# A change to a kernel

A Trainium2 kernel in raw Bass for eight cores. Each change is traced through the code before it is run; then its result is given, and at the end why.

## The inputs

From the reference program:

~~~python
D_MODEL = 1024
BATCH = 1
SEQ = 1024
DEPTH = 1
DEC_BATCH = 8
DEC_SEQ = 1
PAST_LEN = 8192
PAGE_SIZE = 128
MIX_WIDTH = D_MODEL
MLSTM_WIDTH = MIX_WIDTH // 2
N_MLSTM_HEADS = 4
MLSTM_HEAD_DIM = MLSTM_WIDTH // N_MLSTM_HEADS
POOL_WIDTH = MIX_WIDTH - MLSTM_WIDTH
POOL_WINDOWS = (2, 4, 8, 16)
N_POOL_GROUPS = len(POOL_WINDOWS)
POOL_GROUP_DIM = POOL_WIDTH // N_POOL_GROUPS
POOL_BUF = max(POOL_WINDOWS) - 1
D_FF = -(-8 * D_MODEL // (3 * 256)) * 256
CHUNK = 128
IN_COLS = 4 * MLSTM_WIDTH + 2 * N_MLSTM_HEADS + POOL_WIDTH
EPS = 1e-6
kernel_name = "hymba_mlstm_multiscale_pool_decoder_step"
_drawn_inputs = setup_inputs
def setup_inputs(seed: int = 0) -> dict:
    key = jax.random.key(seed)
    ks = jax.random.split(key, 20)
    H, dh = N_MLSTM_HEADS, MLSTM_HEAD_DIM
    nrm = jax.random.normal
    f32 = jnp.float32
    b_i = 0.1 * nrm(ks[6], (DEPTH, H), f32)
    b_f = 3.0 + 0.5 * nrm(ks[7], (DEPTH, H), f32)
    return {
        "x_prompt": nrm(ks[0], (BATCH, SEQ, D_MODEL), f32),
        "x_sample": nrm(ks[1], (DEC_BATCH, DEC_SEQ, D_MODEL), f32),
        "state_mlstm_C": 0.05 * nrm(ks[2], (DEPTH, DEC_BATCH, H, dh, dh), f32),
        "state_mlstm_n": 0.5 * nrm(ks[3], (DEPTH, DEC_BATCH, H, dh), f32),
        "state_mlstm_m": nrm(ks[4], (DEPTH, DEC_BATCH, H), f32),
        "state_pool_buf": nrm(ks[5], (DEPTH, DEC_BATCH, POOL_BUF, POOL_WIDTH), f32),
        "g_mix": 1.0 + 0.05 * nrm(ks[8], (DEPTH, D_MODEL), f32),
        "w_in": nrm(ks[9], (DEPTH, D_MODEL, IN_COLS), f32) * D_MODEL ** -0.5,
        "b_gate": jnp.concatenate([b_i, b_f], axis=-1),
        "g_head": 1.0 + 0.05 * nrm(ks[10], (DEPTH, MLSTM_WIDTH), f32),
        "w_pool": nrm(ks[11], (DEPTH, N_POOL_GROUPS, POOL_GROUP_DIM, POOL_GROUP_DIM), f32) * POOL_GROUP_DIM ** -0.5,
        "pool_scale": 1.0 + 0.1 * nrm(ks[12], (DEPTH, POOL_WIDTH), f32),
        "w_out": nrm(ks[13], (DEPTH, MIX_WIDTH, D_MODEL), f32) * MIX_WIDTH ** -0.5,
        "g_ffn": 1.0 + 0.05 * nrm(ks[14], (DEPTH, D_MODEL), f32),
        "w_gate": nrm(ks[15], (DEPTH, D_MODEL, D_FF), f32) * D_MODEL ** -0.5,
        "w_up": nrm(ks[16], (DEPTH, D_MODEL, D_FF), f32) * D_MODEL ** -0.5,
        "w_down": nrm(ks[17], (DEPTH, D_FF, D_MODEL), f32) * D_FF ** -0.5,
        "g_final": 1.0 + 0.05 * nrm(ks[18], (D_MODEL,), f32),
    }
def setup_inputs(seed=0):
    import zlib
    import numpy as np
    out = dict(_drawn_inputs(seed))
    spreads = {}
    factors = {'g_head': 3.222}
    for name, (base, spread) in spreads.items():
        noise = np.random.default_rng([zlib.crc32(name.encode()), seed]).standard_normal(out[name].shape)
        drawn = base * np.exp(spread * noise) if base else spread * noise
        out[name] = __import__('jax').numpy.asarray(drawn.astype(out[name].dtype))
    for name, factor in factors.items():
        out[name] = (out[name] * factor).astype(out[name].dtype)
    return out
~~~

## The kernel

This version passes the check below. Parts that the changes do not touch are left out, as marked.

~~~python
from contextlib import ExitStack
import numpy as np
import concourse.bass as bass
import concourse.mybir as mybir
F32 = mybir.dt.float32
F32R = mybir.dt.float32r
ACT = mybir.ActivationFunctionType
ALU = mybir.AluOpType
AX = mybir.AxisListType
NCORES = 8
P = 128
T, D = 1024, 1024
KT = D // P
H = G = 4
W = H * P
BUF = 15
# ... lines 17 to 22 stand in the diff
SAMPLE = N - 1
CHUNK = slice(0, P)
EPS = 1e-6
NEG = -1e30
KSCALE = float(P) ** -0.5
# ... lines 28 to 31 left out
    out, at = {}, 0
# ... lines 33 to 37 left out
CONST, NCONST = spans(CONST_COLS)
J_KV, J_Q = 0, KT
# ... lines 40 to 44 left out
J_DOWN = J_GU + 2 * FT
DOWN_PARTS = ((0, 8), (8, 16), (16, FT))
NCH = J_DOWN + len(DOWN_PARTS) * KT
K1 = 2
NRING = 8
NMORE = (4, 7, 5)
NSLOT = NRING + sum(NMORE)
J_MORE = J_Q + NRING
# ... lines 53 to 67 stand in the diff
    "dve_pool": "pool_mean*4 s_win*4 s_pool_mean pooled s_kv s_C",
# ... lines 69 to 76 left out
def trunk_program():
    nc = bass.Bass("TRN2", target_bir_lowering=False)
    def inp(name, shape):
        return nc.dram_tensor(name, shape, F32, kind="ExternalInput").ap()
    def outp(name, shape):
        return nc.dram_tensor(name, shape, F32, kind="ExternalOutput").ap()
    x_own_d = inp("x_own", [P, KT, E])
# ... lines 84 to 90 stand in the diff
    w_out_d = inp("w_out", [KT, P, KT, P])
    w_gu_d = inp("w_gu", [2 * FT, P, KT, P])
# ... lines 93 to 103 left out
    at = [base]
    def place(name, shape, dt=F32):
        size = 4
        for n in shape[1:]:
            size *= n
        t = nc.alloc_sbuf_tensor_at(name, shape, dt, offset=at[0])
        at[0] += size + (-size) % 32
        return t
    vecs = place("vecs_sb", [P, NVEC])
    consts = place("consts_sb", [P, NCONST])
    ones = place("ones", [P, P])
    eps = place("eps", [P, 1])
    half = place("half", [P, H])
    x_own = place("x_own_sb", [P, KT, E])
# ... lines 118 to 132 stand in the diff
    lf_total = place("lf_total", [P, H])
    e_hist = place("e_hist", [P, HT, H])
    e_peak = place("e_peak", [P, H])
    w_hist = place("w_hist", [P, HT, H])
    top = place("top", [H, 2])
    m_diag = place("m_diag", [H, H])
    gi = place("gi", [H, 2, N])
    gf = place("gf", [H, 2, N])
    fabs = place("fabs", [H, N])
    b_row = place("b_row_sb", [H, P])
    m_row = place("m_row", [H, P])
    ib_row = place("ib_row", [H, P])
    r_row = place("r_row", [H, P])
    em_row = place("em_row", [H, P])
    g_row = place("g_row", [H, P])
    cols = place("cols", [P, 2, H])
# ... lines 149 to 152 left out
    s_bc = place("s_bc", [P, 3, H])
# ... lines 154 to 161 stand in the diff
    xh_mov = [place(f"xh_mov{i}", [P, 2, KT, P], F32R) for i in range(3)]
    hist_end = at[0]
    k_hist = place("k_hist", [P, HT, W])
    v_hist = place("v_hist", [P, HT, H, P + 1])
    sq = place("sq", [P, KT * E])
    assert at[0] <= nc.sbuf_top, (at[0], nc.sbuf_top)
    at[0] = kv_at
# ... lines 169 to 171 left out
    wt = place("wt", [P, H, P])
    pt = place("pt", [P, H, P])
    qg = place("qg", [P, H, P])
    k_tok = place("k_tok", [P, H, P])
    v_tok = place("v_tok", [P, H, P + 1])
# ... lines 177 to 180 left out
    s_kv = place("s_kv", [P, H, P])
# ... lines 182 to 190 left out
    at[0] = own_at
    hid_f = place("hid_f", [P, 2, N])
    sig = place("sig", [P, 2, N])
    hid = place("hid", [P, FT, N])
# ... lines 195 to 201 stand in the diff
    y_out = place("y_out", [P, KT, N])
    more.append(place("more_2", [P, NMORE[2], KT * P]))
    assert at[0] <= nc.sbuf_top
    slots = [ring[:, i] for i in range(NRING)] + [m[:, i] for m, n in zip(more, NMORE) for i in range(n)]
# ... lines 206 to 208 left out
    def rows(name, first, n):
        return vecs[first:first + n, VEC[name]]
    ident = consts[:, CONST["ident"]]
    before = consts[:, CONST["before"]]
# ... lines 213 to 217 left out
    with ExitStack() as ctx:
        def sem(name):
            return ctx.enter_context(nc.semaphore(name))
        ps = ctx.enter_context(nc.psum_tensor("ps", [P, 8, 512], F32))
        ev, step_value = {}, {}
# ... lines 223 to 229 left out
        def at(name, nth=0):
            return ev[name], step_value[name][nth - 1]
        vecs_in, consts_in, x_own_in, wg_in, C_in = (sem(n) for n in ("vecs_in", "consts_in", "x_own_in", "wg_in", "C_in"))
        xh_in = [sem(f"xh_in{i}") for i in range(3)]
# ... lines 234 to 244 stand in the diff
        gate_done, gu_done, gu_norm, sig_done, gu_prod, hid_done = (sem(n) for n in (
# ... lines 246 to 264 left out
        def chunk_dims(j):
            if j == J_POOL:
                return G
            if j >= J_DOWN:
                a, b = DOWN_PARTS[(j - J_DOWN) % len(DOWN_PARTS)]
                return b - a
            return KT
        def slot(j):
            return j % NRING if j < J_MORE else (NRING + j - J_MORE) % NSLOT
        def fill(j):
            if j < J_MORE:
                return j // NRING + 1
            rounds, i = divmod(NRING + j - J_MORE, NSLOT)
            return rounds + (J_MORE // NRING if i < NRING else 1)
# ... lines 279 to 285 stand in the diff
            return UNIT_BANK[n]
        def unit_cols(n):
# ... lines 288 to 305 stand in the diff
        def _(sp):
# ... lines 307 to 389 left out
        def _(pool):
            pool.memset(eps[:], EPS).then_inc(ev["ones_set"], 1)
# ... lines 392 to 398 stand in the diff
                pool.tensor_tensor(xh_mov[j % 3][:, 1, ks], xh_raw[:, j % 3, ks], xh_mov[j % 3][:, 0, ks].bitcast(F32),
                                   ALU.subtract).then_inc(xh_lo, 1)
# ... lines 401 to 408 left out
            pool.wait_ge(*at("own_xn_hi"))
            pool.tensor_tensor(xn_mov[:, :, 1, :], own_f[:, :, C0:E], xn_mov[:, :, 0, :].bitcast(F32), ALU.subtract)\
# ... lines 411 to 421 stand in the diff
            pool.wait_ge(*at("s_bc"))
# ... lines 423 to 440 left out
            pool.tensor_tensor(s_col[:, 9, :], s_col[:, 8, :], half[:], ALU.pow).then_inc(ev["s_rstd"], 1)
        @block.scalar
# ... lines 443 to 455 stand in the diff
                act.wait_ge(first_in[j], 16)
                act.activation(xh_mov[j][:, 0, 0:K1], xh_raw[:, j, 0:K1], ACT.Copy).then_inc(ev["first_hi"], 1)
            def hist_square(j):
                act.wait_ge(xh_in[j % 3], 16 * (j // 3 + 1))
                if j:
                    act.wait_ge(xh_ssq, j)
# ... lines 462 to 479 stand in the diff
            first_hi(1)
            hi(1)
            hist_hi(0)
# ... lines 483 to 489 stand in the diff
            hi(3)
# ... lines 491 to 498 left out
            act.activation(own_rstd[:], ps[:, 7, 0:E], ACT.Sqrt, bias=eps[:], scale=1.0 / D).then_inc(ev["own_std"], 1)
            hi(7)
# ... lines 501 to 532 stand in the diff
            act.activation(gabs[:], gabs[:], ACT.Exp, scale=-1.0).then_inc(ev["f_exp"], 1)
# ... lines 534 to 537 left out
            act.wait_ge(*at("r_row"))
            act.activation(g_row[:], r_row[:], ACT.Exp, bias=top[:, 1:2]).then_inc(ev["g_row"], 1)
# ... lines 540 to 548 stand in the diff
            act.wait_ge(*at("h_out"))
# ... lines 550 to 575 left out
        def _(dve):
# ... lines 577 to 580 left out
            def along(col, n):
                p, k = col.shape
                return col.rearrange("p (k a) -> p k a", a=1).to_broadcast([p, k, n])
# ... lines 584 to 594 left out
            def hist_sum(j):
                dve.wait_ge(xh_sq, j + 1)
# ... lines 597 to 624 stand in the diff
                    ins = dve.scalar_tensor_tensor(out=s_acc[:], in0=raw_chunk(k), scalar=xs, in1=s_acc[:], op0=ALU.mult,
                                                   op1=ALU.add)
                ins.then_inc(s_added, 1)
# ... lines 628 to 631 left out
            dve.tensor_tensor(wg_f[:], wg_raw[:], along(vec("g_mix"), 2 * H), ALU.mult).then_inc(ev["wg_scaled"], 1)
            lo(2)
# ... lines 634 to 641 stand in the diff
                              ALU.subtract).then_inc(ev["wg_lo"], 1)
            dve.wait_ge(*at("own_sq"))
            dve.tensor_reduce(own_rstd[:], sq_own.rearrange("p k t -> p t k"), AX.X, ALU.add).then_inc(ev["own_ssq"], 1)
# ... lines 645 to 647 left out
            dve.wait_ge(*at("own_std"))
# ... lines 649 to 695 stand in the diff
            dve.tensor_scalar(gf[:, 0, :], gf[:, 0, :], 0.0, None, ALU.min).then_inc(ev["row_min"], 1)
            dve.wait_ge(*at("row_min"))
            dve.wait_ge(*at("row_ln"))
            dve.tensor_tensor(gf[:, 0, :], gf[:, 0, :], fabs[:], ALU.subtract).then_inc(ev["row_lf"], 1)
            dve.wait_ge(*at("f_min"))
            dve.wait_ge(*at("f_ln"))
            dve.tensor_tensor(lf[:], lf[:], gabs[:], ALU.subtract).then_inc(ev["hist_lf"], 1)
            dve.wait_ge(*at("hist_lf"))
            dve.tensor_reduce(lf_total[:], lf[:].rearrange("p j h -> p h j"), AX.X, ALU.add).then_inc(ev["lf_sum"], 1)
            dve.wait_ge(*at("row_lf"))
            dve.tensor_tensor_scan(b_row[:], ones[0:H, :], f_own, 0.0, ALU.mult, ALU.add).then_inc(ev["b_scan"], 1)
            dve.wait_ge(*at("b_scan"))
            dve.tensor_tensor(ib_row[:], i_own, b_row[:], ALU.subtract).then_inc(ev["ib_row"], 1)
# ... lines 709 to 711 left out
            dve.tensor_copy(top[:, 1:2], ps[0:H, 6, TOTAL_COL:TOTAL_COL + 1]).then_inc(ev["hist_total"], 1)
            dve.wait_ge(*at("hist_e"))
            dve.tensor_reduce(e_peak[:], e_hist[:].rearrange("p j h -> p h j"), AX.X, ALU.max).then_inc(ev["e_max"], 1)
            dve.wait_ge(*at("e_turned"))
            dve.tensor_reduce(top[:, 0:1], ps[0:H, 6, 0:P], AX.X, ALU.max).then_inc(ev["e_top"], 1)
            dve.wait_ge(*at("e_top"))
            dve.wait_ge(*at("hist_total"))
            dve.tensor_tensor(top[:, 1:2], top[:, 1:2], top[:, 0:1], ALU.max).then_inc(ev["m_start"], 1)
            dve.wait_ge(*at("m_start"))
            dve.tensor_scalar(m_diag[:], ident[0:H, 0:H], top[:, 1:2], None, ALU.mult).then_inc(ev["m_diag"], 1)
            dve.tensor_tensor_scan(m_row[:], f_own, i_own, top[:, 1:2], ALU.add, ALU.max).then_inc(ev["m_scan"], 1)
            dve.wait_ge(*at("m_spread"))
# ... lines 724 to 729 stand in the diff
            dve.tensor_tensor(s_row[:, 1:2], s_row[:, 0:1], s_i, ALU.max).then_inc(ev["s_m"], 1)
            dve.wait_ge(*at("s_m"))
# ... lines 732 to 756 stand in the diff
# ... lines 757 to 763 left out
# ... lines 764 to 770 stand in the diff
# ... lines 771 to 825 left out
# ... lines 826 to 832 stand in the diff
            dve.tensor_tensor(C_s[:], C_s[:], s_kv[:], ALU.add).then_inc(ev["s_C"], 1)
# ... lines 834 to 890 left out
        def _(pe):
# ... lines 892 to 896 left out
            def own_gates():
                pe.wait_ge(*at("own_xn_lo"))
                pe.wait_ge(*at("wg_lo"))
                out = ps[0:96 + H, 7, 0:2 * N].rearrange("q (a t) -> q a t", a=2)
                for k in range(KT):
                    ins = pe.matmul(out, wg_row[:, k, :], xn_mov[:, k], start=k == 0, stop=k == KT - 1)
                ins.then_inc(ev["gates_done"], 1)
            def unit_begin(n):
# ... lines 905 to 911 stand in the diff
                    pe.wait_ge(*at("k_by_tok"))
            def own_unit(n):
# ... lines 914 to 919 left out
                if n == U_Q:
                    pe.wait_ge(*at("own_hn"))
# ... lines 922 to 927 stand in the diff
                        first, last = begin and i == 0, end and i == len(ks) - 1
                        if j < 2 and k == 0:
                            pe.wait_ge(*at("first_hi", j + 1))
                        elif j == HT:
                            pe.wait_ge(*at("own_xn_lo"))
                        elif j < 2 and k == K1 or j >= 2 and first:
# ... lines 934 to 976 stand in the diff
                    ins = pe.matmul(out[:, h * P:(h + 1) * P], ident[0:n, h:h + 1].to_broadcast([n, P]), rows_,
                                    start=True, stop=True)
                return ins
# ... lines 980 to 982 left out
            kv_tokens((0, 1), range(0, OWN_NORM_AFTER), end=False)
# ... lines 984 to 1022 stand in the diff
            for d in range(1, HT):
                pe.matmul(ps[:, 6, d * H:HT * H], ones[:], lf[:, 0:HT - d, :].rearrange("p j h -> p (j h)"),
# ... lines 1025 to 1038 stand in the diff
                ins = pe.matmul(ps[:, 6, h:h + 1], s_acc[:, h * P:(h + 1) * P], ones[:, 0:1], start=True, stop=True)
# ... lines 1040 to 1048 stand in the diff
            pe.wait_ge(*at("em_row"))
# ... lines 1050 to 1066 left out
                                    start=j == 0, stop=j == HT - 1)
# ... lines 1068 to 1074 stand in the diff
            pe.wait_ge(unit_evac, U_U)
# ... lines 1076 to 1093 left out
            for h in range(H):
# ... lines 1095 to 1101 stand in the diff
            own_unit(U_O + 3)
# ... lines 1103 to 1183 left out
def kernel(x_prompt, x_sample, state_mlstm_C, state_mlstm_n, state_mlstm_m, state_pool_buf, g_mix, w_in, b_gate, g_head,
# ... lines 1185 to 1187 left out
        return np.asarray(a, dtype=np.float32)
# ... lines 1189 to 1193 left out
    w = arr(w_in)[0]
# ... lines 1195 to 1201 stand in the diff
        "w_out": tiles(w_out[0]),
# ... lines 1203 to 1205 left out
    bias = arr(b_gate)[0]
    b_row = np.zeros((P, 1), np.float32)
    b_row[0:H, 0], b_row[32:32 + H, 0] = bias[0:H], bias[H:]
    i = np.arange(P)
    ident = np.eye(P, dtype=np.float32)
    before = (i[:, None] < i[None, :]).astype(np.float32)
# ... lines 1212 to 1248 left out
    def tokens(c):
        return res[c]["y"].transpose(2, 1, 0).reshape(N, D)
# ... lines 1251 to 1262 left out
    return tuple(np.ascontiguousarray(a) for a in (
        y_prompt, y_sample, C_prompt, n_prompt, m_prompt, buf_prompt, C_sample, n_sample, m_sample, buf_sample))
~~~

## The check

Each version is built for the chip and then run in the instruction-level simulator with its race detector on. The run must end, and the outputs must be finite and agree with the reference within bounds. A version can fail by a data race, a semaphore race, a deadlock, NaN or inf, wrong values, a read of memory that it has not written, or a refusal by the build. The simulator fills memory that was never written with NaN and refuses most reads of bytes that still belong to an earlier tile.

## Change 1, to the kernel above

~~~diff
--- before.py
+++ after.py
@@ -17,6 +17,8 @@
 WINDOWS = (2, 4, 8, 16)
 FT = 2816 // P
 HT = T // P - 1
+KV = 2 * W + 2 * H
+VG = W // 2 + H
 E = BUF + P + 1
 N = P + 1
 C0 = E - N
@@ -53,15 +55,15 @@
 U_Q, U_U, U_O, U_POOL = 0, H, 2 * H, 3 * H
 UNITS = 4 * H
 STEPS = {
-    "pool_set": "ones_set*2 half_set rows_zeroed v_ones first_lo*2 ubuf_first own_xn_lo",
+    "pool_set": "ones_set*2 half_set rows_zeroed first_lo*2 ubuf_first own_xn_lo",
     "pool_second": "v_tok_one s_decayed win1 win2 win3 win4 h_rstd s_rstd",
-    "act_norm": "first_hi*2 wg_hi*3 own_sq own_std own_xn_hi",
+    "act_norm": "first_hi*2 wg_hi*2 own_sq own_std own_xn_hi hist_std",
     "act_gates": "gates_rows row_abs row_exp row_ln f_abs f_exp f_ln hist_w g_row em_row s_exp",
     "act_heads": "k_by_tok w_exp h_squared",
     "act_roots": "ffn_std y_std",
-    "dve_norm": "wg_scaled wg_lo*3 own_ssq own_rstd own_xn own_hn",
-    "dve_gates": "rows_out row_sum*2 g_sum*2 g_scaled g_bias g_all f_min row_min row_lf hist_lf lf_sum b_scan ib_row hist_e "
-                 "hist_total e_max e_top m_start m_diag m_scan e_rel r_row",
+    "dve_norm": "wg_scaled wg_lo*2 own_ssq own_rstd own_xn own_hn hist_rstd hist_coef std_out",
+    "dve_gates": "rows_out row_sum*2 g_scaled g_bias g_all f_min row_min row_lf hist_lf lf_sum b_scan ib_row hist_e "
+                 "hist_total e_max e_top m_start m_diag m_scan e_rel r_row hist_wr",
     "dve_decode_gates": "s_f s_m s_args*3 s_diag",
     "dve_chunk": "v_by_tok s_k_out k_by_channel cols_out s_bc state_before exponent gend_out q_scaled weighed wv_out",
     "dve_heads": "den_neg den_max den_inv h_out ubuf_last s_ki s_nf s_n s_nq h_ssq h_mean",
@@ -84,7 +86,7 @@
     x_hist_d = inp("x_hist", [HT, P, KT, P])
     vecs_d = inp("vecs", [P, NVEC])
     consts_d = inp("consts", [P, NCONST])
-    w_kv_d = inp("w_kv", [KT, P, 2 * W])
+    w_kv_d = inp("w_kv", [KT, P, KV])
     w_g_d = inp("w_g", [P, KT, 2 * H])
     w_quo_d = inp("w_quo", [3 * H, P, KT, P])
     w_pool_d = inp("w_pool", [P, G, P])
@@ -118,15 +120,17 @@
     hn = place("hn", [P, KT, E])
     wg_raw = nc.alloc_sbuf_tensor_at("wg_raw", [P, KT, 2 * H], F32, offset=at[0])
     wg_f = nc.alloc_sbuf_tensor_at("wg_f", [P, KT, 2 * H], F32, offset=at[0] + KT * 2 * H * 4)
+    own_f = nc.alloc_sbuf_tensor_at("own_f", [P, KT, E], F32, offset=at[0] + 2 * KT * 2 * H * 4)
+    own_f_end = at[0] + 2 * KT * 2 * H * 4 + KT * E * 4
     k_fm = place("k_fm", [P, H, N])
-    s_acc = place("s_acc", [P, 2 * W])
-    ring = place("ring", [P, NRING, KT * P])
-    wg = place("wg", [P, KT, 4 * H], F32R)
+    s_acc = place("s_acc", [P, KV])
+    assert own_f_end <= at[0]
+    ring = place("ring", [P, NRING, KV])
     wg_row = place("wg_row", [P, KT, 96 + H], F32R)
-    g_rows = place("g_rows", [4 * H, P])
     own_rows = place("own_rows", [96 + H, N])
     own_rstd = place("own_rstd", [P, E])
     hist_rstd = place("hist_rstd", [P, 3, HT])
+    w_rel = place("w_rel", [P, HT, H])
     ghist = place("ghist", [P, HT, 2 * H])
     gabs = place("gabs", [P, HT, H])
     lf = place("lf", [P, HT, H])
@@ -154,8 +158,8 @@
     s_col = place("s_col", [P, 12, H])
     ubuf = place("ubuf", [P, G, BUF + 1])
     kv_at = at[0]
-    kv_hi = place("kv_hi", [P, KT, 2 * W], F32R)
-    kv_lo = place("kv_lo", [P, KT, 2 * W], F32R)
+    kv_hi = place("kv_hi", [P, KT, KV], F32R)
+    kv_lo = place("kv_lo", [P, KT, KV], F32R)
     own_at = at[0]
     xn_mov = place("xn_mov", [P, KT, 2, N], F32R)
     xh_raw = place("xh_raw", [P, 3, KT, P])
@@ -195,7 +199,6 @@
     more.append(place("more_1", [P, NMORE[1], KT * P]))
     assert at[0] <= hist_end
     at[0] = hist_end
-    own_f = nc.alloc_sbuf_tensor_at("own_f", [P, KT, E], F32, offset=hist_end)
     sq2 = place("sq2", [P, KT, N])
     rstd2 = place("rstd2", [P, N])
     y_g = place("y_g", [P, KT, N])
@@ -234,11 +237,10 @@
         first_in = [sem(f"first_in{i}") for i in range(2)]
         ring_in = [sem(f"ring_in{i}") for i in range(NSLOT)]
         stored = sem("stored")
-        xh_hi, xh_lo, xh_sq, xh_ssq, xh_sum, xh_std, xh_rstd, xh_scale = (sem(n) for n in (
-            "xh_hi", "xh_lo", "xh_sq", "xh_ssq", "xh_sum", "xh_std", "xh_rstd", "xh_scale"))
+        xh_hi, xh_lo, xh_sq, xh_ssq, xh_sum = (sem(n) for n in ("xh_hi", "xh_lo", "xh_sq", "xh_ssq", "xh_sum"))
         w_hi, w_lo = sem("w_hi"), sem("w_lo")
-        kv_done, gates_hist, gates_out, gates_turned, k_evac, v_evac, wv_pool, wv_dve = (sem(n) for n in (
-            "kv_done", "gates_hist", "gates_out", "gates_turned", "k_evac", "v_evac", "wv_pool", "wv_dve"))
+        kv_done, g_evac, k_evac, v_evac, wv_pool, wv_dve = (sem(n) for n in (
+            "kv_done", "g_evac", "k_evac", "v_evac", "wv_pool", "wv_dve"))
         unit_done, s_added, unit_evac, o_evac, pool_evac = (sem(n) for n in (
             "unit_done", "s_added", "unit_evac", "o_evac", "pool_evac"))
         out_done, resid, x_gained, x_sq = (sem(n) for n in ("out_done", "resid", "x_gained", "x_sq"))
@@ -279,7 +281,14 @@
         def chunk_in(j):
             return ring_in[slot(j)], 16 * fill(j)
         def raw_chunk(j):
-            return slots[slot(j)][:, 0:chunk_dims(j) * P]
+            return slots[slot(j)][:, 0:KV if j < J_Q else chunk_dims(j) * P]
+        def own_values(t):
+            return t.rearrange("p (a c) -> p a c", a=2)[:, :, 0:W // 2]
+        def hist_bank(j):
+            return 3 * (j % 2)
+        def hist_vg(j):
+            b = hist_bank(j)
+            return ps[:, b + 1:b + 3, 0:VG]
         def weights(j):
             return raw_chunk(j).rearrange("p (k n) -> p k n", n=P)
         def unit_bank(n):
@@ -288,18 +297,20 @@
             return E if U_U <= n < U_O else N
         def own(n):
             return x_own[:, n, C0:E]
-        UNIT_BANK = (5,) + (3, 2) * (U_POOL // 2 - 1) + (3, 7, 4, 2, 3)
+        K_BANK, V_BANK, WORK_BANK = 3, 4, 2
+        UNIT_BANK = (5,) + (4, 3) * (U_POOL // 2 - 1) + (4, 7, 2, 3, 4)
         GU_BANK = (0, 2, 4)
-        OUT_BANK = (7, 4, 2, 3) * 2
+        OUT_BANK = (7, 2, 3, 4) * 2
         FIRST_MORE = {J_MORE: ((kv_done, HT + 1), (xh_sq, HT)), J_MORE + NMORE[0] + NMORE[1]: (at("outer_done"), (xh_ssq, HT))}
         WARM_UP = 11
         OWN_NORM_AFTER = 5
         GATES_AFTER = 4
-        KV_BREAKS = (5, 7)
+        SUMS_AFTER = 4
+        SUMS_IN = {2: (0,), 3: (1, 2), 4: (3,), 5: (4, 5), 6: (6,)}
+        OWN_BREAKS = (3, 5, 6)
         WV_POOL = (0, 1, 2)
         TOTAL_COL = 64
         SSQ_COL = 2 * N
-        GTOK_COL = 2 * P
         DOWN_BANK = (7, 0, 2, 3, 4, 5, 1, 7)
         block = ctx.enter_context(nc.Block())
         @block.sync
@@ -392,7 +403,6 @@
             pool.memset(ones[:], 1.0).then_inc(ev["ones_set"], 1)
             pool.memset(half[:], -0.5).then_inc(ev["half_set"], 1)
             pool.memset(wg_row[:].bitcast(F32), 0.0).then_inc(ev["rows_zeroed"], 1)
-            pool.memset(v_hist[:, :, :, P:P + 1], 1.0).then_inc(ev["v_ones"], 1)
             def hist_lo(j):
                 pool.wait_ge(xh_hi, j + 1)
                 ks = slice(K1 if j < 2 else 0, KT)
@@ -411,11 +421,12 @@
                 .then_inc(ev["own_xn_lo"], 1)
             for j in range(3, HT):
                 hist_lo(j)
-            pool.wait_ge(*at("hist_w"))
+            pool.wait_ge(*at("hist_wr"))
+            pool.wait_ge(*at("std_out"))
             for j in WV_POOL:
                 pool.wait_ge(v_evac, j + 1)
                 pool.tensor_tensor(v_hist[:, j], v_hist[:, j],
-                                   w_hist[:, j, :].rearrange("p (h a) -> p h a", a=1).to_broadcast([P, H, P + 1]),
+                                   w_rel[:, j, :].rearrange("p (h a) -> p h a", a=1).to_broadcast([P, H, P + 1]),
                                    ALU.mult).then_inc(wv_pool, 1)
             pool.wait_ge(kv_done, HT + 1)
             pool.memset(v_tok[:, :, P:P + 1], 1.0).then_inc(ev["v_tok_one"], 1)
@@ -443,13 +454,12 @@
         def _(act):
             def hi(j):
                 act.wait_ge(*chunk_in(j))
-                for cols_ in (slice(0, W), slice(W, 2 * W)) if j == 0 else (slice(0, 2 * W),):
+                for cols_ in (slice(0, W), slice(W, KV)) if j == 0 else (slice(0, KV),):
                     act.activation(kv_hi[:, j, cols_], raw_chunk(j)[:, cols_], ACT.Copy, scale=vec("g_mix", j)).then_inc(w_hi, 1)
             def hist_hi(j):
                 act.wait_ge(xh_in[j % 3], 16 * (j // 3 + 1))
                 if j >= 3:
                     act.wait_ge(kv_done, j - 2)
-                    act.wait_ge(gates_hist, j - 2)
                 ks = slice(K1 if j < 2 else 0, KT)
                 act.activation(xh_mov[j % 3][:, 0, ks], xh_raw[:, j % 3, ks], ACT.Copy).then_inc(xh_hi, 1)
             def first_hi(j):
@@ -462,18 +472,9 @@
                 else:
                     act.wait_ge(*at("own_ssq"))
                 act.activation(sq_h, xh_raw[:, j % 3], ACT.Square).then_inc(xh_sq, 1)
-            def hist_root(j):
-                act.wait_ge(xh_sum, j + 1)
-                act.activation(hist_rstd[:, 0, j:j + 1], ps[:, 7, SSQ_COL + j:SSQ_COL + j + 1], ACT.Sqrt, bias=eps[:], scale=1.0 / D)\
-                   .then_inc(xh_std, 1)
             def hist_keys(j):
                 act.wait_ge(kv_done, j + 1)
-                act.wait_ge(xh_scale, j + 1)
-                if j == 0:
-                    act.wait_ge(*at("own_hn"))
-                    act.wait_ge(*at("own_xn_lo"))
-                act.activation(k_hist[:, j], ps[:, 2 * (j % 3), :], ACT.Copy, scale=hist_rstd[:, 2, j:j + 1])\
-                   .then_inc(k_evac, 1)
+                act.activation(k_hist[:, j], ps[:, hist_bank(j), :], ACT.Copy).then_inc(k_evac, 1)
             first_hi(0)
             act.wait_ge(vecs_in, 16)
             hi(0)
@@ -483,7 +484,6 @@
             hist_hi(1)
             hi(2)
             act.wait_ge(*at("wg_scaled"))
-            act.activation(wg[:, :, 0:2 * H], wg_f[:], ACT.Copy).then_inc(ev["wg_hi"], 1)
             act.wait_ge(*at("rows_zeroed"))
             act.activation(wg_row[:, :, 0:H], wg_f[:, :, 0:H], ACT.Copy).then_inc(ev["wg_hi"], 1)
             act.activation(wg_row[:, :, 32:32 + H], wg_f[:, :, H:2 * H], ACT.Copy).then_inc(ev["wg_hi"], 1)
@@ -501,32 +501,37 @@
             hist_square(0)
             act.wait_ge(*at("own_xn"))
             act.activation(xn_mov[:, :, 0, :], own_f[:, :, C0:E], ACT.Copy).then_inc(ev["own_xn_hi"], 1)
-            for j in range(1, 3):
-                hist_square(j)
-            hist_root(0)
+            hist_keys(0)
+            hist_keys(1)
             hist_hi(3)
-            hist_keys(0)
-            hist_root(1)
-            hist_keys(1)
-            for j in range(3, HT):
-                hist_square(j)
-                hist_root(j - 1)
-                if j + 1 < HT:
-                    hist_hi(j + 1)
-                hist_keys(j - 1)
-                if j == GATES_AFTER + 1:
-                    act.wait_ge(*at("rows_out"))
-                    act.activation(gi[:, 0, :], own_rows[0:H], ACT.Identity, bias=rows("b_row", 0, H))
-                    act.activation(gf[:, 0, :], own_rows[32:32 + H], ACT.Identity, bias=rows("b_row", 32, H))
-                    act.activation(gi[:, 1, :], own_rows[64:64 + H], ACT.Copy)
-                    act.activation(gf[:, 1, :], own_rows[96:96 + H], ACT.Copy).then_inc(ev["gates_rows"], 1)
-            hist_root(HT - 1)
+            hist_square(1)
+            hist_square(2)
+            hist_hi(4)
+            hist_square(3)
+            hist_keys(2)
+            hist_hi(5)
+            hist_square(4)
+            hist_keys(3)
+            hist_hi(6)
+            hist_square(5)
+            hist_square(6)
+            hist_keys(4)
+            act.wait_ge(*at("rows_out"))
+            act.activation(gi[:, 0, :], own_rows[0:H], ACT.Identity, bias=rows("b_row", 0, H))
+            act.activation(gf[:, 0, :], own_rows[32:32 + H], ACT.Identity, bias=rows("b_row", 32, H))
+            act.activation(gi[:, 1, :], own_rows[64:64 + H], ACT.Copy)
+            act.activation(gf[:, 1, :], own_rows[96:96 + H], ACT.Copy).then_inc(ev["gates_rows"], 1)
+            hist_keys(5)
+            act.wait_ge(xh_sum, HT)
+            act.activation(hist_rstd[:, 0, :], ps[:, 7, SSQ_COL:SSQ_COL + HT], ACT.Sqrt, bias=eps[:], scale=1.0 / D)\
+               .then_inc(ev["hist_std"], 1)
             act.wait_ge(*at("row_sum"))
             act.activation(fabs[:], gf[:, 0, :], ACT.Abs).then_inc(ev["row_abs"], 1)
             act.wait_ge(*at("row_abs"))
             act.activation(fabs[:], fabs[:], ACT.Exp, scale=-1.0).then_inc(ev["row_exp"], 1)
             act.wait_ge(*at("row_exp"))
             act.activation(fabs[:], fabs[:], ACT.Ln, bias=ones[0:H, 0:1]).then_inc(ev["row_ln"], 1)
+            hist_keys(HT - 1)
             act.wait_ge(*at("g_all"))
             act.activation(gabs[:], ghist[:, :, H:2 * H], ACT.Abs).then_inc(ev["f_abs"], 1)
             act.wait_ge(*at("f_abs"))
@@ -540,9 +545,8 @@
             act.activation(em_row[:], m_row[:], ACT.Exp, scale=-1.0).then_inc(ev["em_row"], 1)
             act.wait_ge(*at("s_args"))
             act.activation(s_row[:, 2:5], s_row[:, 2:5], ACT.Exp).then_inc(ev["s_exp"], 1)
-            hist_keys(HT - 1)
             act.wait_ge(kv_done, HT + 1)
-            act.activation(k_tok[:], ps[:, 2 * (HT % 3), :].rearrange("p (h t) -> p h t", h=H), ACT.Copy, scale=KSCALE)\
+            act.activation(k_tok[:], ps[:, K_BANK, :].rearrange("p (h t) -> p h t", h=H), ACT.Copy, scale=KSCALE)\
                .then_inc(ev["k_by_tok"], 1)
             act.wait_ge(*at("exponent"))
             act.activation(wt[:], wt[:], ACT.Exp).then_inc(ev["w_exp"], 1)
@@ -597,28 +601,18 @@
                 if j >= 2:
                     dve.wait_ge(xh_sum, j - 1)
                 dve.tensor_reduce(hist_ssq[:, j % 2, :], sq_h.rearrange("p k t -> p t k"), AX.X, ALU.add).then_inc(xh_ssq, 1)
-            def gates_evac(j):
-                dve.wait_ge(gates_hist, j + 1)
-                if j:
-                    dve.wait_ge(gates_turned, j)
-                dve.tensor_reduce(g_rows[:], ps[0:4 * H, 6, 0:2 * P].rearrange("q (a t) -> q t a", a=2), AX.X, ALU.add)\
-                   .then_inc(gates_out, 1)
-            def hist_scale(j):
-                dve.wait_ge(xh_std, j + 1)
-                dve.reciprocal(hist_rstd[:, 1, j:j + 1], hist_rstd[:, 0, j:j + 1]).then_inc(xh_rstd, 1)
-                dve.wait_ge(xh_rstd, j + 1)
-                dve.tensor_scalar(hist_rstd[:, 2, j:j + 1], hist_rstd[:, 1, j:j + 1], KSCALE, None, ALU.mult)\
-                   .then_inc(xh_scale, 1)
+            def hist_gates(j):
+                dve.wait_ge(kv_done, j + 1)
+                dve.tensor_copy(ghist[:, j, :].rearrange("p (a h) -> p a h", a=2), hist_vg(j)[:, :, W // 2:VG]).then_inc(g_evac, 1)
             def hist_values(j):
                 dve.wait_ge(kv_done, j + 1)
-                if j == 0:
-                    dve.wait_ge(*at("own_xn_lo"))
-                dve.tensor_scalar(v_hist[:, j, :, 0:P], ps[:, 2 * (j % 3) + 1, :].rearrange("p (h t) -> p h t", h=H),
-                                  hist_rstd[:, 1, j:j + 1], None, ALU.mult).then_inc(v_evac, 1)
+                dve.tensor_copy(v_hist[:, j, :, 0:P].rearrange("p (a h) t -> p a h t", a=2),
+                                hist_vg(j)[:, :, 0:W // 2].rearrange("p a (h t) -> p a h t", t=P)).then_inc(v_evac, 1)
             def sample_product(k):
                 xs = hn[:, k, E - 1:E]
                 if k == 0:
                     dve.wait_ge(*at("own_hn"))
+                    dve.wait_ge(*at("own_xn_lo"))
                     ins = dve.tensor_scalar(s_acc[:], raw_chunk(k), xs, None, ALU.mult)
                 else:
                     dve.wait_ge(s_added, k)
@@ -634,8 +628,6 @@
             lo(3)
             lo(4)
             dve.wait_ge(*at("wg_hi"))
-            dve.tensor_tensor(wg[:, :, 2 * H:4 * H], wg_f[:], wg[:, :, 0:2 * H].bitcast(F32), ALU.subtract)\
-               .then_inc(ev["wg_lo"], 1)
             dve.tensor_tensor(wg_row[:, :, 64:64 + H], wg_f[:, :, 0:H], wg_row[:, :, 0:H].bitcast(F32), ALU.subtract)\
                .then_inc(ev["wg_lo"], 1)
             dve.tensor_tensor(wg_row[:, :, 96:96 + H], wg_f[:, :, H:2 * H], wg_row[:, :, 32:32 + H].bitcast(F32),
@@ -649,47 +641,45 @@
             dve.reciprocal(own_rstd[:], own_rstd[:]).then_inc(ev["own_rstd"], 1)
             dve.wait_ge(*at("own_rstd"))
             dve.tensor_tensor(own_f[:], x_own[:], across(own_rstd[:], KT), ALU.mult).then_inc(ev["own_xn"], 1)
-            hist_sum(0)
             dve.wait_ge(*at("own_xn"))
             dve.tensor_tensor(hn[:], own_f[:], along(vec("g_mix"), E), ALU.mult).then_inc(ev["own_hn"], 1)
+            hist_sum(0)
+            for j in range(2):
+                hist_gates(j)
+                hist_values(j)
             hist_sum(1)
-            gates_evac(0)
             hist_sum(2)
-            hist_scale(0)
-            hist_values(0)
-            gates_evac(1)
-            hist_scale(1)
-            hist_values(1)
+            for k in range(2):
+                sample_product(k)
             for j in range(3, HT):
-                hist_sum(j)
-                gates_evac(j - 1)
-                hist_scale(j - 1)
-                hist_values(j - 1)
-                for k in range(3 * (j - 3), min(3 * (j - 2), KT)):
-                    sample_product(k)
                 if j == GATES_AFTER + 1:
                     dve.wait_ge(*at("gates_done"))
                     dve.tensor_reduce(own_rows[:], ps[0:96 + H, 7, 0:2 * N].rearrange("q (a t) -> q t a", a=2), AX.X, ALU.add)\
                        .then_inc(ev["rows_out"], 1)
-            gates_evac(HT - 1)
-            hist_scale(HT - 1)
+                hist_sum(j)
+                hist_gates(j - 1)
+                hist_values(j - 1)
+                for k in range(2 * (j - 2), min(2 * (j - 1), KT)):
+                    sample_product(k)
             f_own, i_own = gf[:, 0, CHUNK], gi[:, 0, CHUNK]
             dve.wait_ge(*at("gates_rows"))
             dve.tensor_tensor(gi[:, 0, :], gi[:, 0, :], gi[:, 1, :], ALU.add).then_inc(ev["row_sum"], 1)
             dve.tensor_tensor(gf[:, 0, :], gf[:, 0, :], gf[:, 1, :], ALU.add).then_inc(ev["row_sum"], 1)
-            dve.wait_ge(gates_turned, HT)
+            dve.wait_ge(*at("hist_std"))
+            dve.reciprocal(hist_rstd[:, 1, :], hist_rstd[:, 0, :]).then_inc(ev["hist_rstd"], 1)
+            dve.wait_ge(*at("hist_rstd"))
+            dve.scalar_tensor_tensor(out=hist_rstd[:, 2, :], in0=hist_rstd[:, 1, :], scalar=KSCALE, in1=hist_rstd[:, 1, :],
+                                     op0=ALU.mult, op1=ALU.mult).then_inc(ev["hist_coef"], 1)
+            dve.tensor_copy(v_hist[:, :, :, P], along(hist_rstd[:, 0, :], H)).then_inc(ev["std_out"], 1)
+            hist_gates(HT - 1)
             dve.wait_ge(consts_in, 16)
-            g_ps = ps[:, 6, GTOK_COL:GTOK_COL + HT * 4 * H].rearrange("p (j q) -> p j q", j=HT)
-            dve.tensor_copy(ghist[:], g_ps[:, :, 0:2 * H]).then_inc(ev["g_sum"], 1)
-            dve.wait_ge(*at("g_sum", 1))
-            dve.tensor_tensor(ghist[:], ghist[:], g_ps[:, :, 2 * H:4 * H], ALU.add).then_inc(ev["g_sum"], 1)
-            dve.wait_ge(*at("g_sum"))
-            dve.wait_ge(xh_rstd, HT)
+            dve.wait_ge(g_evac, HT)
             dve.tensor_tensor(ghist[:], ghist[:], along(hist_rstd[:, 1, :], 2 * H), ALU.mult).then_inc(ev["g_scaled"], 1)
             dve.wait_ge(*at("g_scaled"))
             dve.tensor_tensor(ghist[:], ghist[:], across(vec("b_tok"), HT), ALU.add).then_inc(ev["g_bias"], 1)
             dve.wait_ge(*at("g_bias"))
             dve.tensor_tensor(ghist[:], ghist[:], pad, ALU.add).then_inc(ev["g_all"], 1)
+            hist_values(HT - 1)
             dve.wait_ge(*at("g_all"))
             dve.tensor_scalar(lf[:], ghist[:, :, H:2 * H], 0.0, None, ALU.min).then_inc(ev["f_min"], 1)
             dve.wait_ge(*at("row_abs"))
@@ -724,6 +714,9 @@
             dve.tensor_tensor(e_hist[:], e_hist[:], across(ps[:, 6, 0:H], HT), ALU.subtract).then_inc(ev["e_rel"], 1)
             dve.wait_ge(*at("m_scan"))
             dve.tensor_tensor(r_row[:], b_row[:], m_row[:], ALU.subtract).then_inc(ev["r_row"], 1)
+            dve.wait_ge(*at("hist_w"))
+            dve.wait_ge(*at("hist_coef"))
+            dve.tensor_tensor(w_rel[:], w_hist[:], along(hist_rstd[:, 2, :], H), ALU.mult).then_inc(ev["hist_wr"], 1)
             s_i, s_fg = gi[:, 0, SAMPLE:SAMPLE + 1], gf[:, 0, SAMPLE:SAMPLE + 1]
             dve.tensor_tensor(s_row[:, 0:1], s_fg, rows("m0", 0, H), ALU.add).then_inc(ev["s_f"], 1)
             dve.wait_ge(*at("s_f"))
@@ -732,25 +725,24 @@
             dve.tensor_tensor(s_row[:, 2:3], s_i, s_row[:, 1:2], ALU.subtract).then_inc(ev["s_args"], 1)
             dve.tensor_tensor(s_row[:, 3:4], s_row[:, 0:1], s_row[:, 1:2], ALU.subtract).then_inc(ev["s_args"], 1)
             dve.tensor_scalar(s_row[:, 4:5], s_row[:, 1:2], -1.0, None, ALU.mult).then_inc(ev["s_args"], 1)
-            hist_values(HT - 1)
-            dve.wait_ge(*at("hist_w"))
-            dve.wait_ge(*at("v_ones"))
+            dve.wait_ge(*at("std_out"))
+            dve.wait_ge(*at("hist_wr"))
             for j in range(HT):
                 if j not in WV_POOL:
                     dve.wait_ge(v_evac, j + 1)
-                    dve.tensor_tensor(v_hist[:, j], v_hist[:, j], along(w_hist[:, j, :], P + 1), ALU.mult)\
+                    dve.tensor_tensor(v_hist[:, j], v_hist[:, j], along(w_rel[:, j, :], P + 1), ALU.mult)\
                        .then_inc(wv_dve, 1)
             dve.wait_ge(*at("s_exp"))
             dve.tensor_tensor(s_diag[:], across(ident[0:H, 0:H], 3), along(s_row[:, 2:5], H), ALU.mult)\
                .then_inc(ev["s_diag"], 1)
             dve.wait_ge(kv_done, HT + 1)
-            dve.tensor_copy(v_tok[:, :, 0:P], ps[:, 2 * (HT % 3) + 1, :].rearrange("p (h t) -> p h t", h=H))\
+            dve.tensor_copy(v_tok[:, :, 0:P], ps[:, V_BANK, :].rearrange("p (h t) -> p h t", h=H))\
                .then_inc(ev["v_by_tok"], 1)
             dve.wait_ge(*at("s_k_sum"))
             dve.tensor_scalar(k_fm[:, :, SAMPLE], ps[:, 6, 0:H], KSCALE, None, ALU.mult).then_inc(ev["s_k_out"], 1)
             unit(U_Q)
             dve.wait_ge(*at("k_turned"))
-            dve.tensor_copy(k_fm[:, :, CHUNK], ps[:, 4, :].rearrange("p (h t) -> p h t", h=H)).then_inc(ev["k_by_channel"], 1)
+            dve.tensor_copy(k_fm[:, :, CHUNK], ps[:, WORK_BANK, :].rearrange("p (h t) -> p h t", h=H)).then_inc(ev["k_by_channel"], 1)
             unit(U_Q + 1)
             dve.wait_ge(*at("cols_turned"))
             dve.tensor_copy(cols[:].rearrange("p a h -> p (a h)"), ps[:, 6, 0:2 * H]).then_inc(ev["cols_out"], 1)
@@ -764,7 +756,7 @@
             dve.wait_ge(*at("r_spread"))
             dve.wait_ge(*at("cols_out"))
             for h in range(H):
-                ins = dve.scalar_tensor_tensor(out=wt[:, h, :], in0=ps[:, 4, h * P:(h + 1) * P], scalar=cols[:, 0, h:h + 1],
+                ins = dve.scalar_tensor_tensor(out=wt[:, h, :], in0=ps[:, WORK_BANK, h * P:(h + 1) * P], scalar=cols[:, 0, h:h + 1],
                                                in1=cap, op0=ALU.add, op1=ALU.min)
             ins.then_inc(ev["exponent"], 1)
             dve.wait_ge(*at("g_spread"))
@@ -826,7 +818,7 @@
             dve.wait_ge(*at("s_pool_mean"))
             dve.tensor_tensor(means[:], means[:], u_fm[:, :, C0:E], ALU.subtract).then_inc(ev["pooled"], 1)
             dve.wait_ge(*at("v_spread"))
-            dve.tensor_tensor(s_kv[:], ps[:, 4, :].rearrange("p (h t) -> p h t", h=H), along(s_col[:, 0, :], P), ALU.mult)\
+            dve.tensor_tensor(s_kv[:], ps[:, WORK_BANK, :].rearrange("p (h t) -> p h t", h=H), along(s_col[:, 0, :], P), ALU.mult)\
                .then_inc(ev["s_kv"], 1)
             dve.wait_ge(*at("s_kv"))
             dve.wait_ge(*at("s_decayed"))
@@ -905,7 +897,7 @@
                 if n >= 2:
                     pe.wait_ge(unit_evac, n - 1)
                 if n == U_Q:
-                    pe.wait_ge(v_evac, 6)
+                    pe.wait_ge(v_evac, HT - 1)
                 elif n == U_Q + 1:
                     pe.wait_ge(*at("v_by_tok"))
                 elif n == U_Q + 2:
@@ -922,6 +914,14 @@
                 plain(ps[:, unit_bank(n), 0:c], j, lambda k: hn[:, k, E - c:E], range(KT)).then_inc(unit_done, 1)
             def tokens(j, x, k):
                 return xn_mov[:, k, x, CHUNK] if j == HT else xh_mov[j % 3][:, x, k, :]
+            def kv_parts(j):
+                keys = lambda t: t[:, 0:W]
+                if j == HT:
+                    return ((ps[:, K_BANK, :], keys),
+                            (ps[:, V_BANK, :].rearrange("p (a c) -> p a c", a=2), lambda t: own_values(t[:, W:KV])))
+                b = hist_bank(j)
+                return ((ps[:, b, :], keys), (ps[:, b + 1, 0:VG], lambda t: t[:, W:W + VG]),
+                        (ps[:, b + 2, 0:VG], lambda t: t[:, W + VG:KV]))
             def kv_tokens(tiles, ks, begin=True, end=True):
                 for i, k in enumerate(ks):
                     for j in tiles:
@@ -934,43 +934,23 @@
                             pe.wait_ge(xh_lo, j + 1)
                         if j == 0 and k:
                             pe.wait_ge(w_hi, k + 2)
-                        if first:
-                            if j >= 3:
-                                pe.wait_ge(k_evac, j - 2)
-                                pe.wait_ge(v_evac, j - 2)
+                        if first and j >= 2:
+                            pe.wait_ge(k_evac, min(j, HT) - 1)
+                            pe.wait_ge(v_evac, min(j, HT) - 1)
                         for x, w in ((0, kv_hi), (1, kv_hi), (0, kv_lo)):
                             if j < 2 and k == 0 and x:
                                 pe.wait_ge(*at("first_lo", j + 1))
                             if j == 0 and w is kv_lo:
                                 pe.wait_ge(w_lo, k + 1)
-                            for half_ in range(2):
-                                if j == 0 and k == 0 and not x and w is kv_hi:
-                                    pe.wait_ge(w_hi, half_ + 1)
-                                ins = pe.matmul(ps[:, 2 * (j % 3) + half_, :], tokens(j, x, k),
-                                                w[:, k, half_ * W:(half_ + 1) * W],
+                            for part, (out, c) in enumerate(kv_parts(j)):
+                                if j == 0 and k == 0 and not x and w is kv_hi and part < 2:
+                                    pe.wait_ge(w_hi, part + 1)
+                                ins = pe.matmul(out, tokens(j, x, k), c(w[:, k]),
                                                 start=first and x == 0 and w is kv_hi, stop=last and w is kv_lo)
                         if last:
                             ins.then_inc(kv_done, 1)
-            def gate_tokens(j):
-                pe.wait_ge(xh_lo, j + 1)
-                if j == 0:
-                    pe.wait_ge(*at("wg_lo"))
-                if j:
-                    pe.wait_ge(gates_out, j)
-                out = ps[0:4 * H, 6, 0:2 * P].rearrange("q (a t) -> q a t", a=2)
-                for k in range(KT):
-                    ins = pe.matmul(out, wg[:, k, :], xh_mov[j % 3][:, :, k, :], start=k == 0, stop=k == KT - 1)
-                ins.then_inc(gates_hist, 1)
-            def turn_gates(j):
-                pe.wait_ge(gates_out, j + 1)
-                pe.wait_ge(consts_in, 16)
-                first = GTOK_COL + j * 4 * H
-                pe.transpose(ps[:, 6, first:first + 4 * H], g_rows[:], ident[0:4 * H, 0:4 * H])\
-                  .then_inc(gates_turned, 1)
             def sum_squares(j):
                 pe.wait_ge(xh_ssq, j + 1)
-                if j:
-                    pe.wait_ge(xh_std, j)
                 pe.matmul(ps[:, 7, SSQ_COL + j:SSQ_COL + j + 1], hist_ssq[:, j % 2, :], ones[:, 0:1], start=True, stop=True).then_inc(xh_sum, 1)
             def spread(out, rows_, n):
                 for h in range(n):
@@ -984,39 +964,18 @@
             pe.wait_ge(*at("own_ssq"))
             pe.matmul(ps[:, 7, 0:E], ones[:], own_rstd[:], start=True, stop=True).then_inc(ev["own_ssq_sum"], 1)
             kv_tokens((0, 1), range(OWN_NORM_AFTER, KT), begin=False)
-            gate_tokens(0)
-            kv_tokens((2,), range(0, 3), end=False)
-            pe.wait_ge(*at("own_std"))
-            turn_gates(0)
-            gate_tokens(1)
-            sum_squares(0)
-            kv_tokens((2,), range(3, 5), begin=False, end=False)
-            turn_gates(1)
-            gate_tokens(2)
-            sum_squares(1)
-            kv_tokens((2,), range(5, 7), begin=False, end=False)
-            sum_squares(2)
-            kv_tokens((2,), range(7, KT), begin=False)
-            for j in range(3, HT - 1):
-                if j != GATES_AFTER + 1:
-                    sum_squares(j)
-                kv_tokens((j,), range(0, 1), end=False)
-                turn_gates(j - 1)
-                gate_tokens(j)
-                kv_tokens((j,), range(1, KT), begin=False)
-                if j == GATES_AFTER:
-                    pe.wait_ge(xh_std, j + 1)
-                    own_gates()
+            for j in range(2, HT):
+                kv_tokens((j,), range(0, SUMS_AFTER), end=False)
+                if j == 2:
+                    pe.wait_ge(*at("own_std"))
                 elif j == GATES_AFTER + 1:
                     pe.wait_ge(*at("rows_out"))
-                    sum_squares(j)
-            j = HT - 1
-            turn_gates(j - 1)
-            gate_tokens(j)
-            sum_squares(j)
-            kv_tokens((j,), range(0, 1), end=False)
-            turn_gates(j)
-            kv_tokens((j,), range(1, KV_BREAKS[0]), begin=False, end=False)
+                for i in SUMS_IN[j]:
+                    sum_squares(i)
+                if j == GATES_AFTER:
+                    own_gates()
+                kv_tokens((j,), range(SUMS_AFTER, KT), begin=False)
+            kv_tokens((HT,), range(0, OWN_BREAKS[0]), end=False)
             pe.wait_ge(*at("lf_sum"))
             pe.wait_ge(consts_in, 16)
             pe.matmul(ps[:, 6, 0:HT * H], before, lf[:].rearrange("p j h -> p (j h)"), start=True, stop=False)
@@ -1025,14 +984,14 @@
                           start=False, stop=d == HT - 1)
             pe.matmul(ps[0:H, 6, TOTAL_COL:TOTAL_COL + 1], lf_total[:], ones[:, 0:1], start=True, stop=True)\
               .then_inc(ev["prefix_done"], 1)
-            kv_tokens((j,), range(KV_BREAKS[0], KV_BREAKS[1]), begin=False, end=False)
+            kv_tokens((HT,), range(OWN_BREAKS[0], OWN_BREAKS[1]), begin=False, end=False)
             pe.wait_ge(*at("e_max"))
             pe.wait_ge(*at("hist_total"))
             pe.transpose(ps[0:H, 6, 0:P], e_peak[:], ident).then_inc(ev["e_turned"], 1)
-            kv_tokens((j,), range(KV_BREAKS[1], KT), begin=False)
+            kv_tokens((HT,), range(OWN_BREAKS[1], OWN_BREAKS[2]), begin=False, end=False)
             pe.wait_ge(*at("m_diag"))
             pe.matmul(ps[:, 6, 0:H], ones[0:H, :], m_diag[:], start=True, stop=True).then_inc(ev["m_spread"], 1)
-            kv_tokens((HT,), range(KT))
+            kv_tokens((HT,), range(OWN_BREAKS[2], KT), begin=False)
             pe.wait_ge(s_added, KT)
             pe.wait_ge(*at("e_rel"))
             for h in range(H):
@@ -1040,9 +999,9 @@
             ins.then_inc(ev["s_k_sum"], 1)
             own_unit(U_Q)
             pe.wait_ge(*at("k_by_tok"))
-            pe.wait_ge(k_evac, 6)
+            pe.wait_ge(v_evac, HT)
             for h in range(H):
-                ins = pe.transpose(ps[:, 4, h * P:(h + 1) * P], k_tok[:, h, :], ident)
+                ins = pe.transpose(ps[:, WORK_BANK, h * P:(h + 1) * P], k_tok[:, h, :], ident)
             ins.then_inc(ev["k_turned"], 1)
             own_unit(U_Q + 1)
             pe.wait_ge(*at("ib_row"))
@@ -1068,7 +1027,7 @@
             ins.then_inc(ev["outer_done"], 1)
             pe.wait_ge(*at("k_by_channel"))
             pe.wait_ge(*at("r_row"))
-            spread(ps[:, 4, :], r_row[:], H).then_inc(ev["r_spread"], 1)
+            spread(ps[:, WORK_BANK, :], r_row[:], H).then_inc(ev["r_spread"], 1)
             pe.wait_ge(unit_evac, U_Q + 1)
             pe.wait_ge(*at("g_row"))
             spread(ps[:, 5, :], g_row[:], H).then_inc(ev["g_spread"], 1)
@@ -1095,7 +1054,8 @@
                 ins = pe.matmul(nv[:, h // 2, h % 2, :], k_tok[:, h, :], wv[:, h, :], start=True, stop=True)
             ins.then_inc(ev["outer_own"], 1)
             pe.wait_ge(*at("exponent"))
-            pe.matmul(ps[:, 4, :], ones[:], s_acc[:, W:2 * W], start=True, stop=True).then_inc(ev["v_spread"], 1)
+            pe.matmul(ps[:, WORK_BANK, :].rearrange("p (a c) -> p a c", a=2), ones[:], own_values(s_acc[:, W:KV]), start=True,
+                      stop=True).then_inc(ev["v_spread"], 1)
             own_unit(U_O + 2)
             pe.wait_ge(*at("s_nq"))
             pe.matmul(ps[:, 6, 0:H], ones[:], s_col[:, 3, :], start=True, stop=True).then_inc(ev["s_den"], 1)
@@ -1195,7 +1155,8 @@
     x = arr(x_prompt)[0]
     u_at = 4 * W + 2 * H
     shared = {
-        "w_kv": np.ascontiguousarray(w[:, W:3 * W].reshape(KT, P, 2 * W)),
+        "w_kv": np.concatenate([w[:, W:2 * W], w[:, 2 * W:5 * W // 2], w[:, 4 * W:4 * W + H], w[:, 5 * W // 2:3 * W],
+                                w[:, 4 * W + H:u_at]], axis=1).reshape(KT, P, KV),
         "w_g": np.ascontiguousarray(w[:, 4 * W:u_at].reshape(KT, P, 2 * H).transpose(1, 0, 2)),
         "w_quo": np.concatenate([tiles(w[:, 0:W]), tiles(w[:, u_at:]), tiles(w[:, 3 * W:4 * W])]),
         "w_pool": np.ascontiguousarray(arr(w_pool)[0].transpose(1, 0, 2)),
~~~

### Trace

**1. Hunks in order.**
- Constants: `KV = 1032`, `VG = 260`.
- `STEPS`: `v_ones`, one `wg_hi`, one `wg_lo`, `g_sum` go; `hist_std`, `hist_rstd`, `hist_coef`, `std_out`, `hist_wr` come.
- `w_kv_d`, `s_acc`, `ring`, `kv_hi`, `kv_lo` widen to `KV`; `wg`, `g_rows` go; `w_rel` comes; `own_f` moves under `k_fm`/`s_acc`.
- Semaphores: eight removed, `g_evac` added.
- PSUM: tile j takes banks 0-2 or 3-5; own tile 3 and 4; work bank 2; `UNIT_BANK`, `OUT_BANK` renamed.
- Pool, ACT, DVE, PE streams: gates ride in the value matmuls, normalisation moves into `w_rel`, `sum_squares` is regrouped.
- Host: `w_kv` interleaves gate columns.

**2. Column layout.** The host order is k (512), v first half (256), i gates (4), v second half (256), f gates (4): 1032 columns. `kv_parts` cuts 0:512, 512:772, 772:1032, so the outputs are 512, 260 and 260 fp32, each within one 2 KiB bank. `hist_gates` reads columns 256:260 of both banks as (a, h), giving i then f in `ghist`, which is what `ghist[:, :, H:2 * H]` expects. `own_values` turns 520 columns into [2, 260] and keeps 256, matching the 512-column view of `V_BANK`. `v_spread` uses the same shapes on `s_acc[:, W:KV]`. Shapes agree.

**3. Space and the `own_f` overlay.** Bytes per partition: `s_acc` +32, `ring` +256, `w_rel` +128, `kv_*` +512, `wg` and `g_rows` -1024; net -96, so the top falls. `own_f` starts 512 bytes into the overlay and has 8*144*4 = 4608 bytes, ending at 5120; `k_fm` (2080) plus `s_acc` (4128) reach 6208, so the assertion holds. Does `s_acc` overwrite `own_f` while it is read? Its readers are `own_hn`, `own_xn_hi` and the Pool subtraction `own_xn_lo`. The first `s_acc` write waits `at("own_hn")` and the added `at("own_xn_lo")`; Pool itself waited `own_xn_hi`. All three readers are behind it. `k_fm` is written far later. The waits deleted from `hist_keys(0)` and `hist_values(0)` protected the old overlay on `k_hist`, which no longer exists.

**4. Bank reuse between tiles.** Tiles 0 and 1 fill 0-2 and 3-5. Tile 2 waits `k_evac` 1 and `v_evac` 1. Tile 4 waits 3 and 3, so tile 2 is out. Tile 7 waits `min(7, 7) - 1` = 6, so tile 5 has left 3 and 4. Could `hist_gates`, which increments only `g_evac`, still be reading when `v_evac` arrives? `hist_gates(j)` precedes `hist_values(j)` on VectorE, whose queue the Trainium skill's PSUM page calls strict FIFO; the second reads the same two banks. The value increment therefore covers both reads. ACT reads only bank b and DVE b+1 and b+2, so they do not collide.

**5. Later users of the banks.** `U_Q` in bank 5 waits `v_evac, HT - 1` = 6, tile 5's. `U_Q + 1` in bank 4 waits `v_by_tok`, the reader of `V_BANK`. `U_Q + 2` in bank 3 waits `k_by_tok`. The k transposes into bank 2 wait `v_evac, HT`, the last reader of bank 2. `UNIT_BANK` has 1 + 10 + 5 = 16 entries and is the old list under 3→4, 2→3, 4→2, as is `OUT_BANK`. `GU_BANK` is not renamed; the gate/up loops are left out, so their waits cannot be read. Tile 6's keys are in bank 0 as before, so the outer products' hidden waits meet the same situation.

**6. Bank 7.** Column 258+j holds each tile's sum. `sum_squares(0)` follows `own_std`. At j = 4, `sum_squares(3)` then `own_gates`; at j = 5, `rows_out` is awaited before sums 4 and 5. Does `own_gates`' `start=k == 0` damage sums 0-3, now read only at the end? The skill's PSUM page says `first_mm` clears bits over the bank and leaves data it does not write; the gates write columns 0:258 only. Data survives, and no later matmul accumulates on those columns. ACT reads after `xh_sum` 7, when PE has no bank 7 work until the score matmuls (`scored`).

**7. Deadlock, first trips.** ACT: `hist_keys(0)`, `(1)` need `kv_done` 2, which PE gives without tile 2. `hist_hi(3)` needs the slot 0 refill, and square 0 is already done. Square 1 needs `xh_ssq` 1; square 2 needs `xh_ssq` 2; DVE's `hist_sum(2)` needs `xh_sum` 1, given midway through PE tile 2, which needs `k_evac` 1 and `v_evac` 1. It advances.

**8. Middle and last trips.** Square 4 needs `xh_ssq` 4: `hist_sum(3)` needs `xh_sq` 4 and `xh_sum` 2, from PE tile 3, which needs both evacuations at 2. DVE j = 5 waits `gates_done` (PE tile 4), writes `rows_out`, then `hist_sum(5)` needs `xh_sum` 4, also tile 4. PE tile 5's sums 4 and 5 need `xh_ssq` 6, which that DVE trip gives. Square 6 needs `xh_ssq` 6. `hist_keys(4)` follows and releases tile 6. Its sum 6 needs `hist_sum(6)`, which needs `xh_sum` 5. ACT's `xh_sum` 7 wait follows `hist_keys(5)`, needing only tile 5. PE's stop at `lf_sum` needs no part of tile 7. `hist_w` depends on `e_rel`, before DVE's `hist_wr` wait. No cycle.

**9. `xh_mov` reuse.** `hist_hi(j)` lost `gates_hist`; the reader `gate_tokens` went too, and `kv_done, j - 2` covers the remaining reads.

**10. Step numbers.** `at` takes values by listed position, so program order must match. DVE: own_hn, hist_rstd, hist_coef, std_out; then g_scaled to g_all, through r_row, hist_wr. ACT's `hist_std` is last in `act_norm`. `pool_set` drops `v_ones` cleanly. `wg_lo` now counts two. All in order.

**11. Arithmetic and writers.** Keys and values stay unscaled; `w_rel` = w·KSCALE·rstd². For C that restores one rstd on k and one on v. The last column holds std, so n gets KSCALE·rstd·w. For zero-padded tokens std = sqrt(EPS), finite, with zero k and v. `hist_rstd[:, 1]` is awaited before `hist_coef` and `g_scaled`. Pool and DVE await `hist_wr`, `std_out` and `v_evac` before weighting; `std_out` fills all 28 columns formerly set by the memset. The `scalar_tensor_tensor` has an immediate scalar and SBUF inputs on partition 0.

**12. Forecast.** No fault appears in the printed lines. The riskiest new access is the `s_acc` write over `own_f`, closed by `dve.wait_ge(*at("own_xn_lo"))`. Residual doubt lies in hidden lines: `lo`, the chunk DMAs, and the gate/up loops under renamed banks. The version should pass.

Verdict before the run: it passes the check (chance of passing: 83 in 100).

### Result

The version passed the check. It also gave the right result on a Trainium2 chip.

## Why change 1 passed

A near version deadlocked:

~~~text
DeadlockException: Deadlock detected!
simulate(): machine quiescent with 5 timeline(s) still parked — deadlock:
  Core 0: PE waits for DVE, DVE waits for PE.
  Core 0: PE is stuck at I-1595 (EventSemaphore, just before kernel.py:953): dve_gates (Sem107) is 0 and must be >= 1. DVE I-738 (TensorReduce, kernel.py:661) would add 1, but comes 11 instructions after I-727, where DVE is stuck; 22 more instructions would add to it.
  Core 0: DVE is stuck at I-727 (EventSemaphore, just before kernel.py:602): xh_sum (Sem157) is 3 and must be >= 4. PE I-1597 (Matmult, kernel.py:953) would add 1, but comes 2 instructions after I-1595, where PE is stuck; 3 more instructions would add to it.
[cut]
~~~

From that version to this one (the hunks that bear on the fault; one other is left out):

~~~diff
--- before.py
+++ after.py
@@ -307,4 +307,5 @@
         GATES_AFTER = 4
         SUMS_AFTER = 4
+        SUMS_IN = {2: (0,), 3: (1, 2), 4: (3,), 5: (4, 5), 6: (6,)}
         OWN_BREAKS = (3, 5, 6)
         WV_POOL = (0, 1, 2)
@@ -652,4 +653,8 @@
                 sample_product(k)
             for j in range(3, HT):
+                if j == GATES_AFTER + 1:
+                    dve.wait_ge(*at("gates_done"))
+                    dve.tensor_reduce(own_rows[:], ps[0:96 + H, 7, 0:2 * N].rearrange("q (a t) -> q t a", a=2), AX.X, ALU.add)\
+                       .then_inc(ev["rows_out"], 1)
                 hist_sum(j)
                 hist_gates(j - 1)
@@ -657,8 +662,4 @@
                 for k in range(2 * (j - 2), min(2 * (j - 1), KT)):
                     sample_product(k)
-                if j == GATES_AFTER + 1:
-                    dve.wait_ge(*at("gates_done"))
-                    dve.tensor_reduce(own_rows[:], ps[0:96 + H, 7, 0:2 * N].rearrange("q (a t) -> q t a", a=2), AX.X, ALU.add)\
-                       .then_inc(ev["rows_out"], 1)
             f_own, i_own = gf[:, 0, CHUNK], gi[:, 0, CHUNK]
             dve.wait_ge(*at("gates_rows"))
@@ -970,10 +971,8 @@
                 elif j == GATES_AFTER + 1:
                     pe.wait_ge(*at("rows_out"))
-                sum_squares(j - 2)
+                for i in SUMS_IN[j]:
+                    sum_squares(i)
                 if j == GATES_AFTER:
                     own_gates()
-                if j == HT - 1:
-                    sum_squares(HT - 2)
-                    sum_squares(HT - 1)
                 kv_tokens((j,), range(SUMS_AFTER, KT), begin=False)
             kv_tokens((HT,), range(0, OWN_BREAKS[0]), end=False)
~~~

The place most easily broken is the exchange in tile 5 between VectorE and TensorE. TensorE waits `rows_out` there before its sums write bank 7 again; VectorE's `hist_sum(5)` waits `xh_sum` ≥ 4, which means sums 0 to 3.

The near version ran one `sum_squares(j - 2)` per tile up to that point, so sum 3 stood in tile 5 behind the `rows_out` wait, while VectorE placed the `rows_out` reduction after `hist_sum(5)`. Its message shows the cycle: TensorE at I-1595 with `dve_gates` 0 of 1 (`rows_out` is the first name in that list), VectorE at I-727 with `xh_sum` 3 of 4. The missing increments are I-738 and I-1597, each behind its own queue's stop.

This version breaks the cycle twice. `SUMS_IN` puts sum 3 in tile 4, ahead of `own_gates`, and the reduction now precedes `hist_sum(j)`. By the code either move alone removes this pair's cycle (not run). Sums 4 and 5 after `rows_out` still need `xh_ssq` 6, which `hist_sum(5)` gives without needing them. The deciding rule, taken from the code's waits and the message, is that the two in-order streams may not both place the increment that the other waits for behind their own wait on the other.

The trace in hindsight. Step 8 decided it: `rows_out` before `hist_sum(5)`, and `xh_sum` 4 complete in tile 4.

Step 1 is false in "eight removed": `xh_std`, `xh_rstd`, `xh_scale`, `gates_hist`, `gates_out` and `gates_turned` are six semaphores.

Step 3 is false in part where it says that both deleted waits protected the old overlay on `k_hist`: by the printed placements the old `own_f` covered 4608 of the 14336 bytes of `k_hist` and did not reach `v_hist`, so only the waits in `hist_keys(0)` did that, and `hist_values(0)` writes `v_hist`. The conclusion that the waits may go is unaffected.

Step 12 called the `s_acc` overlay the riskiest access; its closing line holds, but the near version's failure lay in the ordering of step 8.

The gate/up loops of step 5, and `lo` and the chunk DMAs of step 12, rested on left-out lines, as did the `hist_w` dependence in step 8. The pass settles those doubts for this check, and the right result on the chip is reported separately.

To carry over. When per-tile reductions are regrouped between two in-order engine streams, check for each wait that its increment does not sit behind a wait the other engine can only meet later, at the trip where a one-off step such as `rows_out` is inserted.
